# A change to a kernel

A Trainium2 kernel in Tile for eight cores. Each change is traced through the code before it is run; then its result is given, and at the end why.

## The inputs

From the reference program:

~~~python
D_MODEL = 1024
BATCH = 1
SEQ = 512
DEPTH = 2
N_META = 16
CHUNK = 64
PAD = CHUNK - N_META
N_MIXERS = 2
RMS_EPS = 1e-6
RET_HEADS = 4
RET_DK = 256
RET_DV = 512
RET_QK = RET_HEADS * RET_DK
RET_V = RET_HEADS * RET_DV
RET_IN = 2 * RET_QK + 2 * RET_V
ROPE_BASE = 10000.0
DN_HEADS = 8
DN_DK = 128
DN_DV = 256
DN_QK = DN_HEADS * DN_DK
DN_V = DN_HEADS * DN_DV
DN_CONV_CH = 2 * DN_QK + DN_V
DN_IN = DN_CONV_CH + DN_V + 2 * DN_HEADS
CONV_K = 4
FFN_HIDDEN = ((8 * D_MODEL + 3 * 256 - 1) // (3 * 256)) * 256
N_RET_LAYERS = (DEPTH + 1) // 2
N_DN_LAYERS = DEPTH // 2
kernel_name = "hybrid_retention_gated_deltanet_meta"
_drawn_inputs = setup_float32
def setup_float32(seed: int = 0) -> dict:
    key = jax.random.key(0)
    ks = jax.random.split(key, 20)
    f32 = jnp.float32
    nrm = lambda k, shape, fan_in: jax.random.normal(k, shape, f32) * (fan_in ** -0.5)
    gain = lambda k, shape: 1.0 + 0.02 * jax.random.normal(k, shape, f32)
    dt = jnp.exp(jax.random.uniform(ks[9], (N_DN_LAYERS, DN_HEADS), f32)
                 * (math.log(0.1) - math.log(0.001)) + math.log(0.001))
    return {
        "x": jax.random.normal(ks[0], (BATCH, SEQ, D_MODEL), f32),
        "meta_tokens": jax.random.normal(ks[1], (N_META, D_MODEL), f32),
        "mix_norm_w": gain(ks[2], (DEPTH, D_MODEL)),
        "ffn_norm_w": gain(ks[3], (DEPTH, D_MODEL)),
        "ret_w_in": nrm(ks[4], (N_RET_LAYERS, D_MODEL, RET_IN), D_MODEL),
        "ret_gn_w": gain(ks[5], (N_RET_LAYERS, RET_DV)),
        "ret_w_out": nrm(ks[6], (N_RET_LAYERS, RET_V, D_MODEL), RET_V),
        "dn_w_in": nrm(ks[7], (N_DN_LAYERS, D_MODEL, DN_IN), D_MODEL),
        "dn_conv_w": nrm(ks[8], (N_DN_LAYERS, CONV_K, DN_CONV_CH), CONV_K),
        "dn_a_log": jnp.log(jax.random.uniform(ks[10], (N_DN_LAYERS, DN_HEADS), f32, 1.0, 16.0)),
        "dn_dt_bias": dt + jnp.log(-jnp.expm1(-dt)),
        "dn_norm_w": gain(ks[11], (N_DN_LAYERS, DN_DV)),
        "dn_w_out": nrm(ks[12], (N_DN_LAYERS, DN_V, D_MODEL), DN_V),
        "ffn_w_gate": nrm(ks[13], (DEPTH, D_MODEL, FFN_HIDDEN), D_MODEL),
        "ffn_w_up": nrm(ks[14], (DEPTH, D_MODEL, FFN_HIDDEN), D_MODEL),
        "ffn_w_down": nrm(ks[15], (DEPTH, FFN_HIDDEN, D_MODEL), FFN_HIDDEN),
        "final_norm_w": gain(ks[16], (D_MODEL,)),
    }
def setup_float32(seed=0):
    import zlib
    import numpy as np
    out = dict(_drawn_inputs(seed))
    spreads = {}
    factors = {'ffn_norm_w': 3.005, 'ret_gn_w': 3.975, 'dn_norm_w': 6.46, 'final_norm_w': 2.86}
    for name, (base, spread) in spreads.items():
        noise = np.random.default_rng([zlib.crc32(name.encode()), seed]).standard_normal(out[name].shape)
        drawn = base * np.exp(spread * noise) if base else spread * noise
        out[name] = __import__('jax').numpy.asarray(drawn.astype(out[name].dtype))
    for name, factor in factors.items():
        out[name] = (out[name] * factor).astype(out[name].dtype)
    return out
def setup_inputs():
    return {k: jnp.asarray(v).astype(jnp.bfloat16) for k, v in setup_float32(0).items()}
~~~

## The kernel

This version passes the check below. Parts that the changes do not touch are left out, as marked.

~~~python
import ml_dtypes
import numpy as np
import concourse.bass as bass
import concourse.tile as tile
from concourse import mybir
F32 = mybir.dt.float32
BF16 = mybir.dt.bfloat16
F16 = mybir.dt.float16
ALU = mybir.AluOpType
ACT = mybir.ActivationFunctionType
AX = mybir.AxisListType
P = 128
D = 1024
NTOK = 528
C = 88
G = 3
T = 2 * C
NCH = 6
EPS = 1e-6
GROUPS = [list(range(8))]
ORDER = "0424343441431304042001303030123010112110310132301322011201222132002012333100201200011222313331312122222000103131202102012010200031211101012301102333201202310201220102102120012010120312023310210021201120121212120120242021120010021211321112002222211100041202212012022401"
def input_shard_spec():
    w8 = ("core_a", "core_b", "hbm")
    return {
        "ret_w_out": (None, None, w8),
        "dn_w_out": (None, None, w8),
        "ffn_w_gate": (None, None, w8),
        "ffn_w_up": (None, None, w8),
        "ffn_w_down": (None, None, w8),
        "ffn_norm_w": (None, w8),
        "final_norm_w": (w8,),
        "dn_a_log": (None, w8),
        "dn_dt_bias": (None, w8),
    }
def _tables():
# ... lines 36 to 63 left out
def kernel(tc, ins, outs):
# ... lines 65 to 75 left out
    with ExitStack() as es:
        E = mybir.EngineType
        es.enter_context(tc.manual_schedule(engines={E.PE, E.DVE, E.Activation, E.Pool}))
        _Build(tc, ins, outs, consts, es).run()
class _Clock:
    LAT = 180.0
    def __init__(self):
        self.free = {"PE": 0.0, "DVE": 0.0, "ACT": 0.0, "POOL": 0.0, "DMA": 0.0}
        self.wrote = {}
        self.last = 0.0
    @staticmethod
    def key(ap):
        return ap.tensor.name
    def send(self, src, dst, nbytes):
        go = max(self.free["POOL"], self.wrote[src][1] + self.LAT) + 50
        self.free["POOL"] = go
        self.free["DMA"] = max(self.free["DMA"], go + 370) + (nbytes * 2.85 if nbytes > 64 else 16)
        arrived = self.free["DMA"] + 350
        self.wrote[dst] = ("DMA", arrived)
        return arrived
    def load(self, after, dst, ns):
        pass
    def store(self, src, ns):
        pass
    def op(self, eng, cost, reads, writes):
        t = self.free[eng]
        for k in reads:
            e, w = self.wrote.get(k, (eng, 0.0))
            t = max(t, w if e == eng else w + self.LAT)
        end = t + cost
        self.free[eng] = end
        for k in writes:
            self.wrote[k] = (eng, end)
        self.last = max(self.last, end)
        return end
def _free(ap):
    n = 1
    for d in ap.shape[1:]:
        n *= d
    return n
class _Engine:
    def __init__(self, clk, name, eng):
        self._clk, self._name, self._eng = clk, name, eng
    def __getattr__(self, op):
        fn = getattr(self._eng, op)
        clk, name = self._clk, self._name
        def call(*args, **kw):
            aps = [a for a in list(args) + list(kw.values()) if hasattr(a, "tensor")]
            out = kw.get("out", args[0] if args else None)
            reads = [clk.key(a) for a in aps if a is not out]
            writes = [clk.key(out)] + ([clk.key(kw["accum_out"])] if "accum_out" in kw else [])
            n = _free(out) if op != "tensor_reduce" else max(_free(a) for a in aps)
            if name == "DVE":
                half = op == "tensor_tensor" and all(a.dtype in (BF16, F16) for a in aps)
                rate = {"tensor_copy": 0.26 if out.dtype == F16 else 1.05, "tensor_tensor_scan": 1.93}.get(op, 1.05)
                cost = 62 + n * (0.52 if half else rate) + (60 if op == "scalar_tensor_tensor" else 0)
            elif name == "ACT":
                cost = 100 + 0.7 * n + (80 if hasattr(kw.get("scale", 1), "tensor") else 0)
            else:
                cost = 660 if kw.get("op") == ALU.pow else 90 + 2.3 * n
            clk.op(name, cost, reads, writes)
            ins_ = fn(*args, **kw)
# ... lines 138 to 141 left out
class _Build:
    def __init__(self, tc, ins, outs, consts, es):
        self.tc, self.nc, self.ins, self.out = tc, tc.nc, ins, outs[0]
        self.clk = _Clock()
        self.V = _Engine(self.clk, "DVE", tc.nc.vector)
        self.A = _Engine(self.clk, "ACT", tc.nc.scalar)
# ... lines 148 to 150 left out
        pool = lambda name, bufs, **kw: es.enter_context(tc.tile_pool(name=name, bufs=bufs, **kw))
        self.cp = pool("const", 1)
        self.wp = pool("weights", 1)
        self.rp = pool("recv", 1)
        self.st = pool("state", 1)
        self.lane = pool("lane", 1)
        self.tmp = pool("tmp", 2)
        self.sm = pool("small", 4)
        self.psp = pool("psp", 6, space=bass.MemoryType.PSUM)
        self.pop = pool("pop", 1, space=bass.MemoryType.PSUM)
    def u(self, pool, shape, dt, name):
        return pool.tile(shape, dt, name=name, tag=name)
    def L(self, g, shape, dt, name, slot=None):
        return self.lane.tile(shape, dt, name=f"{name}{g}", tag=f"{slot or name}_{g}")
    def X(self, shape, dt, name):
        return self.tmp.tile(shape, dt, name=name, tag=name)
    def S(self, shape, name, dt=F32):
        return self.sm.tile(shape, dt, name=name, tag=name)
    def PS(self, shape, name, dt=F32):
        return self.psp.tile(shape, dt, name=name, tag="ps")
    def mm(self, out, lhsT, rhs, start, stop):
        per = 4 if rhs.dtype == F32 else 1
        self.clk.op(
            "PE", max(_free(out), 40) * per / 2.1 + 4, [_Clock.key(lhsT), _Clock.key(rhs)], [_Clock.key(out)]
        )
        self.nc.tensor.matmul(out, lhsT, rhs, start=start, stop=stop)
    def tp(self, out, src, ident):
        self.clk.op("PE", _free(out) / 2.1 + 4, [_Clock.key(src)], [_Clock.key(out)])
        self.nc.tensor.transpose(out, src, ident)
    def load(self):
        nc, ins, u = self.nc, self.ins, self.u
        cp, wp = self.cp, self.wp
        rope_d, dec_d, f32_d, f16_d, bf_d, sel_d = self.consts
        ld = nc.sync.dma_start
        def late(ns, **kw):
            last, key = self.clk.last_dve
            self.hold(ld(**kw), last)
            self.clk.load(key, _Clock.key(kw["out"]), ns)
        la = nc.scalar.dma_start
        xall = wp.tile([C, NCH, D], BF16, name="xall", tag="late")
        x2d = ins["x"][0]
        pid = nc.sync.partition_id()
        head = nc.sync.snap(pid // 2)
        hpar = nc.sync.snap(pid % 2)
        la(out=xall[0:16, 0, :], in_=ins["meta_tokens"][:, :])
        la(out=xall[16:C, 0, :], in_=x2d[0:72, :])
        bfc = u(cp, [P, 2 * P], BF16, "bfc")
        nc.gpsimd.dma_start(out=bfc[:], in_=bf_d[:, :])
        la(out=xall[:, 1:2, :], in_=x2d[72:160, :].rearrange("(c p) d -> p c d", p=C))
        self.ident, self.ones = bfc[:, 0:P], bfc[:, P:2 * P]
        self.xall = xall
        rows0 = u(cp, [8, P], BF16, "rows0")
        nc.gpsimd.dma_start(out=rows0[:], in_=ins["mix_norm_w"][0].rearrange("(k p) -> k p", p=P))
        self.rows0 = rows0
        wr = ins["ret_w_in"][0].rearrange("(k p) c -> p k c", p=P)
        win = {i: wp.tile([P, 8, 256], BF16, name=f"win{i}", tag=f"win{i}") for i in (0, 2, 3)}
        self.win = win
        ld(out=win[0][:], in_=wr[:, :, bass.ds(head * 256 + hpar * 1024, 256)])
        ld(out=win[2][:], in_=wr[:, :, bass.ds(pid * 256 + 2048, 256)])
        ld(out=xall[:, 2:4, :], in_=x2d[160:336, :].rearrange("(c p) d -> p c d", p=C))
        ropet = u(cp, [P, 2, NTOK], F16, "ropet")
        ld(out=ropet[:], in_=rope_d[:, :].rearrange("p (a t) -> p a t", a=2))
        ld(out=win[3][:], in_=wr[:, :, bass.ds(pid * 256 + 4096, 256)])
        ld(out=xall[:, 4:6, :], in_=x2d[336:512, :].rearrange("(c p) d -> p c d", p=C))
        self.ropet = ropet
        self.slot = nc.vector.snap(nc.vector.partition_id() // 2 * 2)
        def load_misc():
            dect = u(cp, [C, C + NTOK], F32, "dect")
            late(657, out=dect[:], in_=dec_d[bass.ds(head, 1)].rearrange("a p x -> (a p) x"))
            self.dect = dect
            sel = u(cp, [P, 8], F32, "sel")
            late(56, out=sel[:], in_=sel_d[bass.ds(pid, 1), :].rearrange("a x -> (a x)").partition_broadcast(P))
            self.sel = sel
        def load_rows():
            rows = u(cp, [24, P], BF16, "rows")
            late(
                112, out=rows[4:6, :],
# ... lines 228 to 241 left out
        def load_consts():
            f32c = u(cp, [P, 2 * C], F32, "f32c")
            late(273, out=f32c[:], in_=f32_d[:, :])
            f16c = u(cp, [C, 5, C], F16, "f16c")
            late(235, out=f16c[:], in_=f16_d[:, :].rearrange("p (a t) -> p a t", a=5))
            self.f16c = f16c
            self.ident32, self.strict_u = f32c[0:C, 0:C], f32c[0:C, C:2 * C]
        def load_xmine():
            xmine = u(cp, [C, NCH, P], BF16, "xmine")
            late(25, out=xmine[0:16, 0, :], in_=ins["meta_tokens"][:, bass.ds(pid * P, P)])
            late(110, out=xmine[16:C, 0, :], in_=x2d[0:72, bass.ds(pid * P, P)])
            late(
                700, out=xmine[:, 1:6, :], in_=x2d[72:512, bass.ds(pid * P, P)].rearrange("(c p) d -> p c d", p=C)
            )
            self.xmine = xmine
        self.wout, self.wgu, self.wdn = [], [], []
        def load_out(l, key, hf):
            if hf == 0:
                self.wout.append(u(wp, [P, 16, P], BF16, f"wout{l}"))
            late(
                800,
                out=self.wout[l][:, 8 * hf:8 * hf + 8, :].rearrange("p (r a) c -> p r (a c)", a=2),
                in_=ins[key][0, 1024 * hf:1024 * hf + 1024].rearrange("(r p a) c -> p r (a c)", p=P, a=2),
            )
        def load_gu(l, i):
            if i == 0:
                self.wgu.append(wp.tile([P, 8, 2, 352], BF16, name=f"wgu{l}", tag="wgu0" if l == 0 else "late"))
            src = ins["ffn_w_up" if i // 2 else "ffn_w_gate"][l].rearrange("(k p) c -> p k c", p=P)
            k = slice(4 * (i % 2), 4 * (i % 2) + 4)
            late(1095, out=self.wgu[l][:, k, i // 2, :], in_=src[:, k, :])
        def load_dn(l, i):
            if i == 0:
                self.wdn.append(u(wp, [P, 8, 3, P], BF16, f"wdn{l}"))
            d = self.wdn[l]
            src = ins["ffn_w_down"][l].rearrange("(r q) c -> q r c", q=352)
            if i < 2:
                r = slice(4 * i, 4 * i + 4)
                late(
                    800,
                    out=d[:, r, 0:2, :].rearrange("p r a c -> p r (a c)"),
                    in_=src[0:256, r].rearrange("(p a) r c -> p r a c", a=2),
                )
            else:
                late(1100, out=d[0:96, :, 2, :], in_=src[256:352])
        wd = ins["dn_w_in"][0].rearrange("(k p) c -> p k c", p=P)
        def load_ba():
            wba = u(wp, [P, 8, 2], BF16, "wba")
            late(450, out=wba[:, :, 0:1], in_=wd[:, :, bass.ds(pid + 6144, 1)])
            late(450, out=wba[:, :, 1:2], in_=wd[:, :, bass.ds(pid + 6152, 1)])
            self.wba = wba
        def load_dn_in(i, hf):
            if hf == 0:
                self.wdq.append(wp.tile([P, 8, 2, P], BF16, name=f"wdq{i}", tag=f"win{i}"))
# ... lines 295 to 304 left out
        self.wdq = []
        def parts(key, need, n, step):
            return [(key if i == n - 1 else None, need if i == 0 else None, lambda i=i: step(i)) for i in range(n)]
        self.first_loads = [
# ... lines 309 to 314 left out
        self.late_loads = [
# ... lines 316 to 320 left out
            ("wba", None, load_ba),
            ("cdiag0", None, lambda: self.conv_diag(0)),
            ("cdiag1", None, lambda: self.conv_diag(1)),
            *parts(("wout", 1), None, 2, lambda i: load_out(1, "dn_w_out", i)),
            *parts(("wgu", 1), "xall", 4, lambda i: load_gu(1, i)),
            *parts(("wdn", 1), None, 3, lambda i: load_dn(1, i)),
        ]
    def setup(self):
        nc, u, cp, rp, st = self.nc, self.u, self.cp, self.rp, self.st
        nh = u(cp, [P, 8], F32, "neghalf")
        self.V.memset(nh[:], -0.5)
        ph = u(cp, [P, 8], F32, "poshalf")
        self.V.memset(ph[:], 0.5)
        self.neghalf, self.poshalf = nh, ph
        self.ones32 = u(cp, [C, P], F32, "ones32")
        self.V.memset(self.ones32[:], 1.0)
        self.zeros = u(cp, [P, C], F32, "zeros")
        self.V.memset(self.zeros[:], 0.0)
        self.hres = [u(st, [P, T], F32, f"h{g}") for g in range(G)]
        self.hs = [u(st, [P, T + 2], BF16, f"hs{g}") for g in range(G)]
        self.hd = [u(st, [P, 3, T], BF16, f"hd{g}") for g in range(G)]
        for g in range(G):
            self.V.memset(self.hs[g][:, T:T + 2], 0.0)
            self.V.memset(self.hd[g][96:P, 2, :], 0.0)
        self.zb = u(cp, [P, P], BF16, "zb")
        self.V.memset(self.zb[:], 0.0)
        self.pot = [self.pop.tile([P, 512], F32, name=f"pot{i}", tag=f"pot{i}") for i in range(2)]
        self.qkr = u(st, [P, 2, 2, NTOK], F16, "qkr")
        self.vall = u(st, [C, NCH, 256], F16, "vall")
        self.cin = u(st, [P, 4, 3 + NTOK], BF16, "cin")
        self.V.memset(self.cin[:, :, 0:3], 0.0)
        self.s32 = u(st, [P, 256], F32, "s32")
        self.V.memset(self.s32[:], 0.0)
        self.A.copy(self.s32[0:1, 0:1], self.s32[0:1, 0:1])
        sbf = u(st, [P, 256], BF16, "sbf0")
        self.V.memset(sbf[:], 0.0)
        self.cur = sbf
        self.colw = u(cp, [P, 24], F32, "colw")
        self.colw0 = u(cp, [P, 8], F32, "colw0")
        self.cdiag = u(cp, [P, 16, P], BF16, "cdiag")
        self.rv_s = [u(rp, [C, 8, 2], F32, f"rvs{g}") for g in range(G)]
        rv_h = [u(rp, [P, 8, T + 2], BF16, f"rvh_{g}") for g in range(G)]
        self.rv_h = [rv_h] * 4
        self.rv_f = [u(rp, [P, 8, 3, T], BF16, f"rvf_{g}") for g in range(G)]
        self.rv_o = [t[:, :, 0:2, :] for t in self.rv_f]
        shared = [t[:] for t in self.rv_s + rv_h + self.rv_f]
        self.cc = self.es.enter_context(
            self.tc.collective(replica_groups=GROUPS, shared_outs=shared, sems=10 * G)
        )
        self.sem_i = 0
        self.done = {}
    def columns(self):
        nc, u, cp = self.nc, self.u, self.cp
        colw = self.colw
        ps = self.PS([P, 24], "ps_rows", BF16)
        nc.tensor.transpose(ps[:], self.rows[:], self.ident[0:24, 0:24])
        self.V.tensor_copy(colw[:], ps[:])
# ... lines 378 to 387 left out
    def conv_diag(self, half):
        for j in range(8 * half, 8 * half + 8):
            self.V.tensor_scalar(
                self.cdiag[:, j, :], self.ident, self.colw[:, 8 + j:9 + j], None, op0=ALU.mult
            )
    def gather(self, dst, src):
        s = self.cc.sems[self.sem_i]
        self.sem_i += 1
        pat = {2: "R p a -> S p R a", 3: "R p a b -> S p R a b"}[len(src.shape)]
        inc = self.cc.remote_dma_broadcast_einops(dst, src, remote_sem=s, repeat=pat)
        self.cc.wait_inc(s, inc, acquire=[dst])
        self.arrive = self.clk.send(_Clock.key(src), _Clock.key(dst), _free(src) * (2 if src.dtype == BF16 else 4))
    def flag(self, key):
        self.done[key] = 1
    def hold(self, dma, other):
        self.tc.add_manual_dep(
            dma.ins, other.ins.name,
            mybir.DependencyInfo(mybir.DependencyClass.Sync, mybir.DependencyReason.DATA),
            reason="keeps the DMA queues short while the exchanges run",
        )
    def b2(self, ap, n=C):
        return ap.unsqueeze(1).to_broadcast([C, 2, n])
    def rsqrt(self, dst, src, n, mul, eps, nm):
        t = self.S([C, n], nm + "_t")
        self.V.tensor_scalar(t[:], src, mul, eps, op0=ALU.mult, op1=ALU.add)
        self.Q.tensor_tensor(dst, t[:], self.neghalf[0:C, 0:n], op=ALU.pow)
    def diag(self, g, col):
        dg = self.L(g, [C, 2, C], BF16, "dg")
        self.V.tensor_tensor(
            dg[:], self.b2(self.ident[0:C, 0:C]), col.unsqueeze(2).to_broadcast([C, 2, C]), op=ALU.mult
        )
        return dg
    def bcast_rows(self, dg, nm):
        pb = self.PS([P, T], nm + "_pb")
        for c in range(2):
            self.mm(pb[:, c * C:(c + 1) * C], self.ones[0:C, :], dg[:, c, :], True, True)
        return pb
    def proj(self, w, xn, nm):
        ps = self.PS([P, 2, T], "pj_" + nm)
        for m in range(2):
            for k in range(8):
                self.mm(ps[:, m, :], w(k, m), xn[:, k, :], k == 0, k == 7)
            if m == 0:
                yield "go"
        return ps
    def silu2(self, ps, out):
        t = self.X([P, 2, T], BF16, "th")
        tt = t[0:ps.shape[0], 0:ps.shape[1], :] if len(ps.shape) == 3 else t[0:ps.shape[0], 0, :]
        self.A.activation(tt, ps, ACT.Tanh, scale=0.5)
        self.V.scalar_tensor_tensor(out, tt, 1.0, ps, op0=ALU.add, op1=ALU.mult)
    def squares(self, g, src):
        n = src.shape[1]
        sq = self.L(g, [P, 2, T], BF16, "sq")
        self.A.activation(sq[:, 0:n, :], src, ACT.Square)
        return sq[:, 0:n, :]
    def sq_cols(self, sq, nm):
        n = sq.shape[1]
        pc = self.PS([C, 2], "pc_" + nm)
        for c in range(2):
            for m in range(n):
                self.mm(pc[:, c:c + 1], sq[:, m, c * C:(c + 1) * C], self.ones[:, 0:1], m == 0, m == n - 1)
        return pc
    def gate_mul(self, g, po, sg, gw):
        og = self.L(g, [P, 2, T], F32, "og")
        for m in range(2):
            self.V.scalar_tensor_tensor(
                og[:, m, :], po[:, m, :], gw[:, m:m + 1], sg[:, m, :], op0=ALU.mult, op1=ALU.mult
            )
        return og
    def gate_send(self, g, og, dg):
        pb = self.bcast_rows(dg, "or")
        snd = self.L(g, [P, 2, T], BF16, "osend")
        self.V.tensor_tensor(
            snd[:], og[:], pb[:].unsqueeze(1).to_broadcast([P, 2, T]), op=ALU.mult
        )
        self.gather(self.rv_o[g], snd[:])
    def out_psum(self, i):
        return self.pot[i % 2][:, 0:2 * T].rearrange("p (m t) -> p m t", m=2)
    def pulses(self):
        while True:
            for _ in range(4):
                self.nc.tensor.matmul(self.pot[0][:, 384:512], self.zb[:], self.zb[:], start=True, stop=True)
            yield
    def wait_for(self, key):
        while key not in self.done:
            yield "poll"
    def x_scale(self, g):
        ss = self.S([C, 2], "ss0")
        for c in range(2):
            junk = self.X([C, D], BF16, "junk")
            self.A.activation(junk[:], self.xall[:, 2 * g + c, :], ACT.Square, accum_out=ss[:, c:c + 1])
        s = self.L(g, [C, 2], F32, "s0")
        self.rsqrt(s[:], ss[:], 2, 1.0 / D, EPS, "n0")
        return s, self.L(g, [C, 2, C], BF16, "xdg")
    def x_diag(self, s, dg):
        self.V.tensor_tensor(
            dg[:], self.b2(self.ident[0:C, 0:C]), s[:].unsqueeze(2).to_broadcast([C, 2, C]), op=ALU.mult
        )
    def x_cols(self, g, right):
        xn = self.L(g, [P, 8, T], BF16, "xn")
        for hf in range(2):
            for c in range(2):
# ... lines 490 to 497 left out
                self.V.tensor_tensor(
                    xn[:, 4 * hf:4 * hf + 4, c * C:(c + 1) * C], pt[:],
                    self.colw0[:, 4 * hf:4 * hf + 4].unsqueeze(2).to_broadcast([P, 4, C]), op=ALU.mult,
                )
        if g == G - 1:
            self.flag("xall")
        return xn
    def rope(self, x, dst, g):
        cs = self.ropet[:, 0, g * T:(g + 1) * T].unsqueeze(1).to_broadcast([P, 2, T])
        sn = self.ropet[:, 1, g * T:(g + 1) * T].unsqueeze(1).to_broadcast([P, 2, T])
        a = self.X([P, 2, T], F16, "ra")
        b = self.X([P, 2, T], F16, "rb")
        self.V.tensor_tensor(a[:], x[:], cs, op=ALU.mult)
        self.V.tensor_tensor(b[:], x[:], sn, op=ALU.mult)
        self.V.tensor_tensor(dst[:, 0, :], a[:, 0, :], b[:, 1, :], op=ALU.subtract)
        self.V.tensor_tensor(dst[:, 1, :], a[:, 1, :], b[:, 0, :], op=ALU.add)
    def stage_a0(self, g):
        nc, win, qkr, vall = self.nc, self.win, self.qkr, self.vall
        raw = g == 0
        yield ("at", [3300, 7900, 11300][g])
        if raw:
            xn = self.x_cols(g, lambda c: self.ident[0:C, 0:C])
            s, dg = self.x_scale(g)
# ... lines 521 to 525 left out
        yield ("at", 5300)
        pq = (yield from self.proj(lambda k, m: win[0][:, k, m * P:(m + 1) * P], xn, "q"))
        if raw:
            self.x_diag(s, dg)
            pb = self.bcast_rows(dg, "xb")
            sb = self.L(g, [P, T], F32, "sb", "eg")
            self.A.copy(sb[:], pb[:])
            row = sb[:].unsqueeze(1).to_broadcast([P, 2, T])
        rx = self.X([P, 2, T], F16, "rx")
        if raw:
            self.V.tensor_tensor(rx[:], pq[:], row, op=ALU.mult)
        else:
            self.A.copy(rx[:], pq[:])
        snd = self.L(g, [P, 2, T], BF16, "osend")
        self.rope(rx, snd[:].bitcast(F16), g)
        self.gather(self.rv_o[g], snd[:])
        if g == G - 1:
            self.flag(("win", 0))
        yield ("at", 6700)
        pv = self.PS([C, 2, 256], "pv")
        for c in range(2):
            for k in range(8):
                self.mm(pv[:, c, :], xn[:, k, c * C:(c + 1) * C], win[2][:, k, :], k == 0, k == 7)
            if c == 0:
                yield "go"
        if raw:
            for c in range(2):
                self.A.activation(vall[:, c, :], pv[:, c, :], ACT.Copy, scale=s[:, c:c + 1])
        else:
            self.A.copy(vall[:, 2 * g:2 * g + 2, :], pv[:])
        if g == G - 1:
            self.flag(("win", 2))
        yield ("at", 10200)
        sg = self.L(g, [P, 2, T], BF16, "sg")
        pg = (yield from self.proj(lambda k, m: win[3][:, k, m::2], xn, "g"))
        if raw:
            gs = self.L(g, [P, 2, T], BF16, "gs0", "cvv")
            self.V.tensor_tensor(gs[:], pg[:], row, op=ALU.mult)
            pg = gs
        self.silu2(pg[:], sg[:])
        if g == G - 1:
            self.flag(("win", 3))
        yield
        self.V.tensor_copy(
            qkr[:, :, :, g * T:(g + 1) * T],
            self.rv_o[g][:, bass.ds(self.slot, 2), :, :].bitcast(F16),
        )
# ... lines 573 to 613 left out
        sq = self.squares(g, po)
        self.flag("columns")
        yield
        yield from self.wait_for("colw")
        pc = self.sq_cols(sq, "o0")
        cs = self.S([C, 2], "ocs")
# ... lines 620 to 626 left out
        )
        tot = self.S([C, 2], "otot")
        self.V.tensor_reduce(tot[:], tm[:].rearrange("p r c -> p c r"), axis=AX.X, op=ALU.add)
        r = self.S([C, 2], "orr")
        self.rsqrt(r[:], tot[:], 2, 1.0 / 512, EPS, "on")
        dg = self.diag(g, r[:])
        yield
        self.gate_send(g, og, dg)
        yield
    def post(self, g, pm, wcol, e):
        nc, hres, snd = self.nc, self.hres, self.hs[g]
        self.V.tensor_tensor(hres[g][:], pm[:], hres[g][:], op=ALU.add)
        sq = self.squares(g, hres[g][:].unsqueeze(1))
        self.A.activation(snd[:, 0:T], hres[g][:], ACT.Copy, scale=wcol)
        yield
        pc = self.sq_cols(sq, "h")
        self.V.tensor_copy(snd[0:C, T:T + 2], pc[:])
        self.gather(self.rv_h[e][g][:], snd[:])
    def scale_col(self, g, e):
        rv = self.rv_h[e][g]
        tot = self.S([C, 2], "ntot")
        self.V.tensor_reduce(
            tot[:], rv[0:C, :, T:T + 2].rearrange("p r c -> p c r"), axis=AX.X, op=ALU.add
        )
        s = self.S([C, 2], "ns")
        self.rsqrt(s[:], tot[:], 2, 1.0 / D, EPS, "nn")
        return s
    def norm_in(self, g, e):
        s = self.scale_col(g, e)
        dg = self.diag(g, s[:])
        yield
        pb = self.bcast_rows(dg, "nb")
        sb = self.X([P, T], BF16, "sb")
        self.A.copy(sb[:], pb[:])
        xn = self.L(g, [P, 8, T], BF16, "xn")
        self.V.tensor_tensor(
            xn[:], self.rv_h[e][g][:, :, 0:T], sb[:].unsqueeze(1).to_broadcast([P, 8, T]), op=ALU.mult
        )
        yield
        return xn
    def stage_b(self, l, g):
        nc = self.nc
# ... lines 669 to 675 left out
        pm = self.PS([P, T], "pmb")
# ... lines 677 to 681 left out
        yield
    def gate_half(self, g, pg, sb, name):
        p, n = pg.shape[0], _free(pg) // T
        shape = [p, n, T]
        row = sb[0:p, :].unsqueeze(1).to_broadcast(shape)
        gs = self.L(g, shape, BF16, name + "g", "cvv")
        self.V.tensor_tensor(gs[:], pg, row, op=ALU.mult)
        th = self.X(shape, BF16, name + "t")
        self.A.activation(th[:], gs[:], ACT.Tanh, scale=0.5)
        sg = self.X(shape, BF16, name + "s")
        self.A.activation(sg[:], th[:], ACT.Copy, scale=0.5, bias=0.5)
        return gs, sg, row
    def stage_c(self, l, g):
        yield from self.wait_for(("wgu", l))
        w, hd, rv = self.wgu[l], self.hd[g], self.rv_h[2 * l][g]
        xr = rv[:, :, 0:T]
        s = self.scale_col(g, 2 * l)
        dg = self.diag(g, s[:])
        pg = (yield from self.proj(lambda k, m: w[:, k, 0, m:256:2], xr, "fg"))
        yield "go"
        pb = self.bcast_rows(dg, "nb")
        sb = self.L(g, [P, T], F32, "sb", "eg")
        self.A.copy(sb[:], pb[:])
        pu = (yield from self.proj(lambda k, m: w[:, k, 1, m:256:2], xr, "fu"))
        gs, sg, row = self.gate_half(g, pg[:], sb, "fa")
        us = self.L(g, [P, 2, T], BF16, "us", "cqk")
        self.V.tensor_tensor(us[:], pu[:], row, op=ALU.mult)
        self.V.tensor_tensor(gs[:], gs[:], sg[:], op=ALU.mult)
        self.V.tensor_tensor(hd[:, 0:2, :], gs[:], us[:], op=ALU.mult)
        yield "go"
        p2 = self.PS([96, 2, T], "f2")
        for u_ in range(2):
            for k in range(8):
                self.mm(p2[:, u_, :], w[:, k, u_, 256:352], xr[:, k, :], k == 0, k == 7)
            if u_ == 0:
                yield "go"
        n2 = self.X([96, 2, T], BF16, "n2")
        self.V.tensor_tensor(n2[:], p2[:], sb[0:96, :].unsqueeze(1).to_broadcast([96, 2, T]), op=ALU.mult)
        t2 = self.X([96, T], BF16, "t2")
        self.A.activation(t2[:], n2[:, 0, :], ACT.Tanh, scale=0.5)
        s2 = self.X([96, T], BF16, "s2")
        self.A.activation(s2[:], t2[:], ACT.Copy, scale=0.5, bias=0.5)
        a2 = self.X([96, T], BF16, "a2")
        self.V.tensor_tensor(a2[:], n2[:, 0, :], n2[:, 1, :], op=ALU.mult)
        self.V.tensor_tensor(hd[0:96, 2, :], a2[:], s2[:], op=ALU.mult)
        self.gather(self.rv_f[g][:], hd[:])
        yield
    def stage_d(self, l, g):
        yield from self.wait_for(("wdn", l))
        pm = self.PS([P, T], "pmd")
        i = 0
        for r in range(8):
            for m in range(3):
                kk = P if m < 2 else 96
                self.mm(pm[:], self.wdn[l][0:kk, r, m, :], self.rv_f[g][0:kk, r, m, :], i == 0, i == 23)
                i += 1
            if r in (2, 5):
                yield "go"
        yield from self.post(g, pm, self.colw[:, 0:1] if l == 0 else self.colw[:, 3:4], 2 * l + 1)
        yield
    def stage_a1(self, g):
        nc, L, S, PS, b2, mm = self.nc, self.L, self.S, self.PS, self.b2, self.mm
        wdq, cin = self.wdq, self.cin
        xn = yield from self.norm_in(g, 1)
        for key in (("wdq", 0), ("wdq", 1), ("wdq", 2), "wba", "consts"):
            yield from self.wait_for(key)
        p0 = (yield from self.proj(lambda k, m: wdq[0][:, k, m, :], xn, "qk"))
        self.A.copy(cin[:, 0:2, 3 + g * T:3 + (g + 1) * T], p0[:])
        pba = PS([C, 2, 2], "pba")
# ... lines 751 to 782 left out
        def conv(pr, dst):
            pcv = PS([P, 2, T], "pcv")
            for m in range(2):
                for t in range(4):
                    j = 2 * pr + m
                    mm(pcv[:, m, :], self.cdiag[:, 4 * j + t, :], cin[:, j, g * T + t:g * T + t + T], t == 0, t == 3)
            self.silu2(pcv[:], dst[:])
# ... lines 790 to 792 left out
        sq = self.squares(g, qk[:])
# ... lines 794 to 825 left out
        nt = L(g, [C, 2, 2, C], F16, "nt")
# ... lines 827 to 843 left out
        self.A.copy(nn[:], ptn[:])
        def masked(eng, src, k, nm):
            o = L(g, [C, 2, C], F16, "mk_" + nm)
            eng.tensor_tensor(o[:], src, b2(self.f16c[:, k, :]), op=ALU.mult)
            return o
# ... lines 849 to 865 left out
        def square(a, at, i):
            pp = PS([C, 2, 2, C], "pp")
            for c in range(2):
                mm(pp[:, c, 0, :], at(c), a(c), True, True)
                mm(pp[:, c, 1, :], a(c), at(c), True, True)
            pn = L(g, [C, 2, 2, C], F16, f"pn{i}")
            self.A.copy(pn[:], pp[:])
            return pn
        def grow(lt, rhs, add, slot, both=True):
            y, x = add
            py = PS([C, 2, C], "py")
# ... lines 877 to 953 left out
        sq = self.squares(g, po)
        og = self.gate_mul(g, po, sg, self.dnh)
        yield "go"
        pc = self.sq_cols(sq, "o1")
# ... lines 958 to 965 left out
        yield
    def stage_out(self, g):
        nc, out = self.nc, self.out
        rv = self.rv_h[3][g]
        s = self.scale_col(g, 3)
        yield "go"
        for c in range(2):
            ch = 2 * g + c
            pt = self.PS([C, 8, P], "pto", BF16)
            for k in range(8):
                self.tp(pt[:, k, :], rv[:, k, c * C:(c + 1) * C], self.ident)
            if c == 0:
                ob = self.L(g, [C, D], BF16, "ob", "xn")
            elif g < 2:
                ob = self.X([C, D], BF16, "junk")
            else:
                ob = self.st.tile([C, D], BF16, name="obl", tag="qkr")
            self.V.tensor_scalar(
                ob[:, 0:512], pt[:, 0:4, :].rearrange("p a b -> p (a b)"), s[:, c:c + 1], None, op0=ALU.mult
            )
            self.A.activation(
                ob[:, 512:1024], pt[:, 4:8, :].rearrange("p a b -> p (a b)"), ACT.Copy, scale=s[:, c:c + 1]
            )
            self.clk.store(_Clock.key(ob[:]), 524)
            if ch == 0:
                nc.sync.dma_start(out=out[0, 0:72, :], in_=ob[16:C, :])
            else:
                o0 = ch * C - 16
                nc.sync.dma_start(out=out[0, o0:o0 + C, :], in_=ob[:])
        yield
    def group(self, g):
        yield
        yield from self.stage_a0(g)
        for l in range(2):
            if l == 1:
                yield from self.stage_a1(g)
            yield from self.stage_b(l, g)
            yield from self.stage_c(l, g)
            yield from self.stage_d(l, g)
        yield from self.stage_out(g)
# ... lines 1006 to 1049 left out
~~~

## The check

Each version is built for the chip and then run in the instruction-level simulator with its race detector on. The run must end, and the outputs must be finite and agree with the reference within bounds. A version can fail by a data race, a semaphore race, a deadlock, NaN or inf, wrong values, a read of memory that it has not written, or a refusal by the build. The simulator fills memory that was never written with NaN and refuses most reads of bytes that still belong to an earlier tile. Tile gives a tile its slot at its first write; tiles of one tag take their slots in the order in which the code first writes them, while other ready work may be reordered; a deadlock over slots is found when the kernel is built.

## Change 1, to the kernel above

~~~diff
--- before.py
+++ after.py
@@ -18,14 +18,12 @@
 NCH = 6
 EPS = 1e-6
 GROUPS = [list(range(8))]
-ORDER = "0424343441431304042001303030123010112110310132301322011201222132002012333100201200011222313331312122222000103131202102012010200031211101012301102333201202310201220102102120012010120312023310210021201120121212120120242021120010021211321112002222211100041202212012022401"
+ORDER = "302444444400033310403333312014001204111021011033202021221023312131203020321210001221001303221121113100022033221301120120300000310102220321010211112012022220310213023012021010102012010323101213212401201421212012121342144201202023212010010220120141211122222000110110222121102022"
 def input_shard_spec():
     w8 = ("core_a", "core_b", "hbm")
     return {
         "ret_w_out": (None, None, w8),
         "dn_w_out": (None, None, w8),
-        "ffn_w_gate": (None, None, w8),
-        "ffn_w_up": (None, None, w8),
         "ffn_w_down": (None, None, w8),
         "ffn_norm_w": (None, w8),
         "final_norm_w": (w8,),
@@ -128,6 +126,8 @@
             if name == "DVE":
                 half = op == "tensor_tensor" and all(a.dtype in (BF16, F16) for a in aps)
                 rate = {"tensor_copy": 0.26 if out.dtype == F16 else 1.05, "tensor_tensor_scan": 1.93}.get(op, 1.05)
+                if op == "tensor_scalar" and out.dtype == BF16:
+                    rate = 0.26
                 cost = 62 + n * (0.52 if half else rate) + (60 if op == "scalar_tensor_tensor" else 0)
             elif name == "ACT":
                 cost = 100 + 0.7 * n + (80 if hasattr(kw.get("scale", 1), "tensor") else 0)
@@ -162,8 +162,8 @@
         return pool.tile(shape, dt, name=name, tag=name)
     def L(self, g, shape, dt, name, slot=None):
         return self.lane.tile(shape, dt, name=f"{name}{g}", tag=f"{slot or name}_{g}")
-    def X(self, shape, dt, name):
-        return self.tmp.tile(shape, dt, name=name, tag=name)
+    def X(self, shape, dt, name, tag=None):
+        return self.tmp.tile(shape, dt, name=name, tag=tag or name)
     def S(self, shape, name, dt=F32):
         return self.sm.tile(shape, dt, name=name, tag=name)
     def PS(self, shape, name, dt=F32):
@@ -192,6 +192,7 @@
         pid = nc.sync.partition_id()
         head = nc.sync.snap(pid // 2)
         hpar = nc.sync.snap(pid % 2)
+        hid = nc.sync.snap(pid * 19 // 7 * 128)
         la(out=xall[0:16, 0, :], in_=ins["meta_tokens"][:, :])
         la(out=xall[16:C, 0, :], in_=x2d[0:72, :])
         bfc = u(cp, [P, 2 * P], BF16, "bfc")
@@ -213,6 +214,7 @@
         ld(out=win[3][:], in_=wr[:, :, bass.ds(pid * 256 + 4096, 256)])
         ld(out=xall[:, 4:6, :], in_=x2d[336:512, :].rearrange("(c p) d -> p c d", p=C))
         self.ropet = ropet
+        self.id16 = u(cp, [P, P], F16, "id16")
         self.slot = nc.vector.snap(nc.vector.partition_id() // 2 * 2)
         def load_misc():
             dect = u(cp, [C, C + NTOK], F32, "dect")
@@ -265,24 +267,33 @@
             )
         def load_gu(l, i):
             if i == 0:
-                self.wgu.append(wp.tile([P, 8, 2, 352], BF16, name=f"wgu{l}", tag="wgu0" if l == 0 else "late"))
+                self.wgu.append(wp.tile([P, 8, 2, 384], BF16, name=f"wgu{l}", tag="wgu0" if l == 0 else "late"))
             src = ins["ffn_w_up" if i // 2 else "ffn_w_gate"][l].rearrange("(k p) c -> p k c", p=P)
             k = slice(4 * (i % 2), 4 * (i % 2) + 4)
-            late(1095, out=self.wgu[l][:, k, i // 2, :], in_=src[:, k, :])
+            late(1190, out=self.wgu[l][:, k, i // 2, :], in_=src[:, k, bass.ds(hid, 384)])
         def load_dn(l, i):
             if i == 0:
                 self.wdn.append(u(wp, [P, 8, 3, P], BF16, f"wdn{l}"))
             d = self.wdn[l]
-            src = ins["ffn_w_down"][l].rearrange("(r q) c -> q r c", q=352)
-            if i < 2:
-                r = slice(4 * i, 4 * i + 4)
+            src = ins["ffn_w_down"][l]
+            def rows(r0, n, q0, q1):
+                first = 19 * r0 // 7 * P
+                v = src[first:first + 384 * n]
+                return v.rearrange("(r q) c -> q r c", q=384)[q0:q1]
+            def pair(ns, r0, n):
                 late(
-                    800,
-                    out=d[:, r, 0:2, :].rearrange("p r a c -> p r (a c)"),
-                    in_=src[0:256, r].rearrange("(p a) r c -> p r a c", a=2),
+                    ns,
+                    out=d[:, r0:r0 + n, 0:2, :].rearrange("p r a c -> p r (a c)"),
+                    in_=rows(r0, n, 0, 256).rearrange("(p a) r c -> p r a c", a=2),
                 )
+            if i == 0:
+                pair(200, 0, 1)
+                pair(600, 1, 3)
+            elif i == 1:
+                pair(800, 4, 4)
             else:
-                late(1100, out=d[0:96, :, 2, :], in_=src[256:352])
+                late(400, out=d[:, 1:3, 2, :], in_=rows(1, 2, 256, 384))
+                late(800, out=d[:, 4:8, 2, :], in_=rows(4, 4, 256, 384))
         wd = ins["dn_w_in"][0].rearrange("(k p) c -> p k c", p=P)
         def load_ba():
             wba = u(wp, [P, 8, 2], BF16, "wba")
@@ -327,6 +338,8 @@
         ]
     def setup(self):
         nc, u, cp, rp, st = self.nc, self.u, self.cp, self.rp, self.st
+        self.zb = u(cp, [P, P], BF16, "zb")
+        self.V.memset(self.zb[:], 0.0)
         nh = u(cp, [P, 8], F32, "neghalf")
         self.V.memset(nh[:], -0.5)
         ph = u(cp, [P, 8], F32, "poshalf")
@@ -341,9 +354,6 @@
         self.hd = [u(st, [P, 3, T], BF16, f"hd{g}") for g in range(G)]
         for g in range(G):
             self.V.memset(self.hs[g][:, T:T + 2], 0.0)
-            self.V.memset(self.hd[g][96:P, 2, :], 0.0)
-        self.zb = u(cp, [P, P], BF16, "zb")
-        self.V.memset(self.zb[:], 0.0)
         self.pot = [self.pop.tile([P, 512], F32, name=f"pot{i}", tag=f"pot{i}") for i in range(2)]
         self.qkr = u(st, [P, 2, 2, NTOK], F16, "qkr")
         self.vall = u(st, [C, NCH, 256], F16, "vall")
@@ -359,11 +369,11 @@
         self.colw0 = u(cp, [P, 8], F32, "colw0")
         self.cdiag = u(cp, [P, 16, P], BF16, "cdiag")
         self.rv_s = [u(rp, [C, 8, 2], F32, f"rvs{g}") for g in range(G)]
-        rv_h = [u(rp, [P, 8, T + 2], BF16, f"rvh_{g}") for g in range(G)]
-        self.rv_h = [rv_h] * 4
+        self.rv_t = [u(rp, [P, 8, 2 * P + 4], BF16, f"rvh_{g}") for g in range(G)]
+        self.rv_h = [t[:, :, 0:T + 2] for t in self.rv_t]
         self.rv_f = [u(rp, [P, 8, 3, T], BF16, f"rvf_{g}") for g in range(G)]
         self.rv_o = [t[:, :, 0:2, :] for t in self.rv_f]
-        shared = [t[:] for t in self.rv_s + rv_h + self.rv_f]
+        shared = [t[:] for t in self.rv_s + self.rv_t + self.rv_f]
         self.cc = self.es.enter_context(
             self.tc.collective(replica_groups=GROUPS, shared_outs=shared, sems=10 * G)
         )
@@ -474,8 +484,8 @@
     def x_scale(self, g):
         ss = self.S([C, 2], "ss0")
         for c in range(2):
-            junk = self.X([C, D], BF16, "junk")
-            self.A.activation(junk[:], self.xall[:, 2 * g + c, :], ACT.Square, accum_out=ss[:, c:c + 1])
+            junk = self.cdiag[0:C, 8 * c:8 * c + 8, :].rearrange("p a b -> p (a b)")
+            self.A.activation(junk, self.xall[:, 2 * g + c, :], ACT.Square, accum_out=ss[:, c:c + 1])
         s = self.L(g, [C, 2], F32, "s0")
         self.rsqrt(s[:], ss[:], 2, 1.0 / D, EPS, "n0")
         return s, self.L(g, [C, 2, C], BF16, "xdg")
@@ -505,8 +515,8 @@
     def rope(self, x, dst, g):
         cs = self.ropet[:, 0, g * T:(g + 1) * T].unsqueeze(1).to_broadcast([P, 2, T])
         sn = self.ropet[:, 1, g * T:(g + 1) * T].unsqueeze(1).to_broadcast([P, 2, T])
-        a = self.X([P, 2, T], F16, "ra")
-        b = self.X([P, 2, T], F16, "rb")
+        a = self.X([P, 2, T], F16, "ra", "fat")
+        b = self.X([P, 2, T], F16, "rb", "fas")
         self.V.tensor_tensor(a[:], x[:], cs, op=ALU.mult)
         self.V.tensor_tensor(b[:], x[:], sn, op=ALU.mult)
         self.V.tensor_tensor(dst[:, 0, :], a[:, 0, :], b[:, 1, :], op=ALU.subtract)
@@ -531,7 +541,7 @@
             sb = self.L(g, [P, T], F32, "sb", "eg")
             self.A.copy(sb[:], pb[:])
             row = sb[:].unsqueeze(1).to_broadcast([P, 2, T])
-        rx = self.X([P, 2, T], F16, "rx")
+        rx = self.X([P, 2, T], F16, "rx", "n2")
         if raw:
             self.V.tensor_tensor(rx[:], pq[:], row, op=ALU.mult)
         else:
@@ -542,24 +552,26 @@
         if g == G - 1:
             self.flag(("win", 0))
         yield ("at", 6700)
-        pv = self.PS([C, 2, 256], "pv")
-        for c in range(2):
-            for k in range(8):
-                self.mm(pv[:, c, :], xn[:, k, c * C:(c + 1) * C], win[2][:, k, :], k == 0, k == 7)
-            if c == 0:
-                yield "go"
+        pv = (yield from self.proj(lambda k, m: win[2][:, k, m * P:(m + 1) * P], xn, "v"))
+        vf = self.L(g, [P, 2, T], F16, "vf", "cvv")
         if raw:
-            for c in range(2):
-                self.A.activation(vall[:, c, :], pv[:, c, :], ACT.Copy, scale=s[:, c:c + 1])
+            self.V.tensor_copy(self.id16[:], self.ident)
+            self.V.tensor_tensor(vf[:], pv[:], row, op=ALU.mult)
         else:
-            self.A.copy(vall[:, 2 * g:2 * g + 2, :], pv[:])
+            self.A.copy(vf[:], pv[:])
+        yield "go"
+        pvt = self.PS([C, 2, 2, P], "pvt", F16)
+        for c in range(2):
+            for m in range(2):
+                self.tp(pvt[:, c, m, :], vf[:, m, c * C:(c + 1) * C], self.id16[:])
+        self.A.copy(vall[:, 2 * g:2 * g + 2, :], pvt[:].rearrange("p c m q -> p c (m q)"))
         if g == G - 1:
             self.flag(("win", 2))
         yield ("at", 10200)
         sg = self.L(g, [P, 2, T], BF16, "sg")
         pg = (yield from self.proj(lambda k, m: win[3][:, k, m::2], xn, "g"))
         if raw:
-            gs = self.L(g, [P, 2, T], BF16, "gs0", "cvv")
+            gs = self.L(g, [P, 2, T], BF16, "gs0", "cqk")
             self.V.tensor_tensor(gs[:], pg[:], row, op=ALU.mult)
             pg = gs
         self.silu2(pg[:], sg[:])
@@ -633,6 +645,22 @@
         yield
         self.gate_send(g, og, dg)
         yield
+    def post_out(self, g, pm):
+        hres = self.hres[g]
+        self.V.tensor_tensor(hres[:], pm[:], hres[:], op=ALU.add)
+        hw = self.X([P, T], BF16, "hw", "t2")
+        self.A.activation(hw[:], hres[:], ACT.Copy, scale=self.colw[:, 3:4])
+        sq = self.squares(g, hres[:].unsqueeze(1))
+        yield
+        pt = self.PS([C, 2, P], "pto", BF16)
+        for c in range(2):
+            self.tp(pt[:, c, :], hw[:, c * C:(c + 1) * C], self.ident)
+        pc = self.sq_cols(sq, "h")
+        snd = self.L(g, [C, 2 * P + 4], BF16, "tsend", "nt")
+        self.A.copy(snd[:, 0:2 * P], pt[:].rearrange("p a b -> p (a b)"))
+        self.V.tensor_copy(snd[:, 2 * P:].bitcast(F32), pc[:])
+        self.gather(self.rv_t[g][0:C], snd[:])
+        yield
     def post(self, g, pm, wcol, e):
         nc, hres, snd = self.nc, self.hres, self.hs[g]
         self.V.tensor_tensor(hres[g][:], pm[:], hres[g][:], op=ALU.add)
@@ -641,18 +669,15 @@
         yield
         pc = self.sq_cols(sq, "h")
         self.V.tensor_copy(snd[0:C, T:T + 2], pc[:])
-        self.gather(self.rv_h[e][g][:], snd[:])
-    def scale_col(self, g, e):
-        rv = self.rv_h[e][g]
+        self.gather(self.rv_h[g], snd[:])
+    def scale_col(self, parts):
         tot = self.S([C, 2], "ntot")
-        self.V.tensor_reduce(
-            tot[:], rv[0:C, :, T:T + 2].rearrange("p r c -> p c r"), axis=AX.X, op=ALU.add
-        )
+        self.V.tensor_reduce(tot[:], parts.rearrange("p r c -> p c r"), axis=AX.X, op=ALU.add)
         s = self.S([C, 2], "ns")
         self.rsqrt(s[:], tot[:], 2, 1.0 / D, EPS, "nn")
         return s
     def norm_in(self, g, e):
-        s = self.scale_col(g, e)
+        s = self.scale_col(self.rv_h[g][0:C, :, T:T + 2])
         dg = self.diag(g, s[:])
         yield
         pb = self.bcast_rows(dg, "nb")
@@ -660,7 +685,7 @@
         self.A.copy(sb[:], pb[:])
         xn = self.L(g, [P, 8, T], BF16, "xn")
         self.V.tensor_tensor(
-            xn[:], self.rv_h[e][g][:, :, 0:T], sb[:].unsqueeze(1).to_broadcast([P, 8, T]), op=ALU.mult
+            xn[:], self.rv_h[g][:, :, 0:T], sb[:].unsqueeze(1).to_broadcast([P, 8, T]), op=ALU.mult
         )
         yield
         return xn
@@ -693,9 +718,9 @@
         return gs, sg, row
     def stage_c(self, l, g):
         yield from self.wait_for(("wgu", l))
-        w, hd, rv = self.wgu[l], self.hd[g], self.rv_h[2 * l][g]
+        w, hd, rv = self.wgu[l], self.hd[g], self.rv_h[g]
         xr = rv[:, :, 0:T]
-        s = self.scale_col(g, 2 * l)
+        s = self.scale_col(rv[0:C, :, T:T + 2])
         dg = self.diag(g, s[:])
         pg = (yield from self.proj(lambda k, m: w[:, k, 0, m:256:2], xr, "fg"))
         yield "go"
@@ -709,35 +734,35 @@
         self.V.tensor_tensor(gs[:], gs[:], sg[:], op=ALU.mult)
         self.V.tensor_tensor(hd[:, 0:2, :], gs[:], us[:], op=ALU.mult)
         yield "go"
-        p2 = self.PS([96, 2, T], "f2")
+        p2 = self.PS([P, 2, T], "f2")
         for u_ in range(2):
             for k in range(8):
-                self.mm(p2[:, u_, :], w[:, k, u_, 256:352], xr[:, k, :], k == 0, k == 7)
+                self.mm(p2[:, u_, :], w[:, k, u_, 256:384], xr[:, k, :], k == 0, k == 7)
             if u_ == 0:
                 yield "go"
-        n2 = self.X([96, 2, T], BF16, "n2")
-        self.V.tensor_tensor(n2[:], p2[:], sb[0:96, :].unsqueeze(1).to_broadcast([96, 2, T]), op=ALU.mult)
-        t2 = self.X([96, T], BF16, "t2")
+        n2 = self.X([P, 2, T], BF16, "n2")
+        self.V.tensor_tensor(n2[:], p2[:], sb[:].unsqueeze(1).to_broadcast([P, 2, T]), op=ALU.mult)
+        t2 = self.X([P, T], BF16, "t2")
         self.A.activation(t2[:], n2[:, 0, :], ACT.Tanh, scale=0.5)
-        s2 = self.X([96, T], BF16, "s2")
+        s2 = self.X([P, T], BF16, "s2")
         self.A.activation(s2[:], t2[:], ACT.Copy, scale=0.5, bias=0.5)
-        a2 = self.X([96, T], BF16, "a2")
+        a2 = self.X([P, T], BF16, "a2")
         self.V.tensor_tensor(a2[:], n2[:, 0, :], n2[:, 1, :], op=ALU.mult)
-        self.V.tensor_tensor(hd[0:96, 2, :], a2[:], s2[:], op=ALU.mult)
+        self.V.tensor_tensor(hd[:, 2, :], a2[:], s2[:], op=ALU.mult)
         self.gather(self.rv_f[g][:], hd[:])
         yield
     def stage_d(self, l, g):
         yield from self.wait_for(("wdn", l))
         pm = self.PS([P, T], "pmd")
-        i = 0
-        for r in range(8):
-            for m in range(3):
-                kk = P if m < 2 else 96
-                self.mm(pm[:], self.wdn[l][0:kk, r, m, :], self.rv_f[g][0:kk, r, m, :], i == 0, i == 23)
-                i += 1
-            if r in (2, 5):
+        tiles = [(r, m) for r in range(8) for m in range(2 if r in (0, 3) else 3)]
+        for i, (r, m) in enumerate(tiles):
+            self.mm(pm[:], self.wdn[l][:, r, m, :], self.rv_f[g][:, r, m, :], i == 0, i == 21)
+            if i in (7, 14):
                 yield "go"
-        yield from self.post(g, pm, self.colw[:, 0:1] if l == 0 else self.colw[:, 3:4], 2 * l + 1)
+        if l == 1:
+            yield from self.post_out(g, pm)
+            return
+        yield from self.post(g, pm, self.colw[:, 0:1], 1)
         yield
     def stage_a1(self, g):
         nc, L, S, PS, b2, mm = self.nc, self.L, self.S, self.PS, self.b2, self.mm
@@ -966,32 +991,19 @@
         yield
     def stage_out(self, g):
         nc, out = self.nc, self.out
-        rv = self.rv_h[3][g]
-        s = self.scale_col(g, 3)
+        rv = self.rv_t[g]
+        s = self.scale_col(rv[0:C, :, 2 * P:].bitcast(F32))
         yield "go"
         for c in range(2):
             ch = 2 * g + c
-            pt = self.PS([C, 8, P], "pto", BF16)
-            for k in range(8):
-                self.tp(pt[:, k, :], rv[:, k, c * C:(c + 1) * C], self.ident)
-            if c == 0:
-                ob = self.L(g, [C, D], BF16, "ob", "xn")
-            elif g < 2:
-                ob = self.X([C, D], BF16, "junk")
-            else:
-                ob = self.st.tile([C, D], BF16, name="obl", tag="qkr")
-            self.V.tensor_scalar(
-                ob[:, 0:512], pt[:, 0:4, :].rearrange("p a b -> p (a b)"), s[:, c:c + 1], None, op0=ALU.mult
-            )
-            self.A.activation(
-                ob[:, 512:1024], pt[:, 4:8, :].rearrange("p a b -> p (a b)"), ACT.Copy, scale=s[:, c:c + 1]
-            )
+            ob = self.L(g, [C, 8, P], BF16, f"ob{c}", ["xn", "osend"][c])
+            self.V.tensor_scalar(ob[:], rv[0:C, :, c * P:(c + 1) * P], s[:, c:c + 1], None, op0=ALU.mult)
             self.clk.store(_Clock.key(ob[:]), 524)
             if ch == 0:
-                nc.sync.dma_start(out=out[0, 0:72, :], in_=ob[16:C, :])
+                nc.sync.dma_start(out=out[0, 0:72, :], in_=ob[16:C].rearrange("p a b -> p (a b)"))
             else:
                 o0 = ch * C - 16
-                nc.sync.dma_start(out=out[0, o0:o0 + C, :], in_=ob[:])
+                nc.sync.dma_start(out=out[0, o0:o0 + C, :], in_=ob[:].rearrange("p a b -> p (a b)"))
         yield
     def group(self, g):
         yield
~~~

### Trace

1. The diff in order.
   - `ORDER` is a new schedule string. The shard spec drops `ffn_w_gate` and `ffn_w_up`.
   - The cost model gets a `tensor_scalar` rate. `X` gains a `tag`.
   - New `hid` on the sync queue; new const tile `id16`.
   - `load_gu` widens to 384 columns; `load_dn` uses 384-row blocks.
   - `zb` memset moves up; the `hd[96:P]` memset goes.
   - `rv_h` becomes a view of `rv_t` [P,8,260].
   - `x_scale` junk moves into `cdiag`. `rope` and `rx` take tags `fat`, `fas`, `n2`.
   - V is projected transposed, then turned by PE through `pvt`. `vf` takes tag `cvv`, `gs0` takes `cqk`.
   - New `post_out`; `scale_col` takes an AP. The third FFN tile is 128 rows; `stage_d` runs 22 matmuls.
   - `stage_out` scales rows directly; tags `xn` and `osend`.

2. Is the uneven FFN split complete? FFN_HIDDEN = (8959 // 768) * 256 = 2816 = 22 tiles of 128. `pid * 19 // 7` for pid 0..7 gives 0, 2, 5, 8, 10, 13, 16, 19. Widths are 2, 3, 3, 2, 3, 3, 3, 3, which sum to 22. Cores 0 and 3 load a third tile that their neighbours own. The last access is 2432 + 384 = 2816, exactly in bounds. With the shard entries gone, gate and up carry all 2816 columns on each core, which `bass.ds(hid, 384)` needs. Register division by 7 is not the `// 2` of the neighbouring lines; no printed line refuses it, and the Trainium skill does not say. This remains as a small build risk.

3. Does `wdn` match? `rows(0,1,..)` starts at 0. `rows(1,3,..)` starts at 256, with r = 1, 2, 3 at 256, 640, 1024, which are tiles 2, 5, 8. `rows(4,4,..)` starts at 1280, with blocks at 1280, 1664, 2048, 2432, which are tiles 10, 13, 16, 19. Third tiles are loaded for r = 1..2 and 4..7. `tiles` uses `range(2 if r in (0, 3) else 3)`, so the unloaded third tiles of 0 and 3 are not read. The count is 2*2 + 6*3 = 22, the last index 21 carries stop, and index 0 carries start. The `(p a)` interleave pairs row 2p+a with gate column `m:256:2`, and the third tile is straight on both sides. All partitions of `hd[:, 2, :]` are written before its gather, so the removed memset leaves no unwritten rows. This closes.

4. PSUM shapes. `p2` [128,2,176] F32 is 1408 bytes, `pvt` F16 is 1024 bytes, and the new `pto` is 512 bytes: one bank each. `pvt`, `vf` and `id16` are all F16, and the Trainium skill's PSUM page has transposes write the input dtype uncast. Each output row of 128 two-byte elements is a unit-step even run starting on a 4-byte boundary, so the two-slot word writes land correctly. The four transposes share a bank without accumulating.

5. Is V the same? `proj` puts channel m*128+q on partition q. Transposing `vf[:, m, c*C:(c+1)*C]` gives [88,128] at `pvt[:, c, m, :]`, and `(m q)` restores the 256 columns of `vall`. In group 0 the factor `row` is the per-token scale that `s[:, c:c+1]` applied before. One PSUM input meets one SBUF input, which VectorE allows.

6. Could group 1 transpose before `id16` exists? Only group 0 writes it. In `ORDER` the first zeros stand at 1, 7, 8, 9, 14, 16, 24. If a digit is one trip, group 0's seventh trip makes the copy at position 24, where group 1 has had two trips (13, 22) and group 2 two (2, 23). Those two cover the bare yield and the first `("at", ...)`. `run` is partly left out; on the printed text the write precedes the reads.

7. Does the junk in `cdiag` destroy convolution weights? `x_scale` writes columns 8c..8c+7, [88,1024], exactly the view. `conv_diag` must come after the last `x_scale`. It reads `colw`, filled by `columns`, and stands in `late_loads` beside `wba`, ahead of `wgu1`, which needs "xall". Lines 316 to 320, where the `wdq` loads reusing `win` slots may stand, are left out. `wdq` reuses tags `win0` and `win2`, whose flags are raised only by group 2 in `stage_a0`, after its `xn`. The printed lines give no reordering the other way; Tile orders the overlapping writes in code order. A residual risk stays here.

8. Can a remote core overwrite `rv_t` while it is being read? The riskiest exchange is the last. A core reaches `self.gather(self.rv_t[g][0:C], snd[:])` only after `stage_d` read `rv_f` from all eight. Each core sends `hd` after `pg`, `pu`, `p2` and `scale_col` have consumed `rv_h[g]`, because all feed `hd`. So every reader is finished. Earlier rounds keep the same chain. Gathers per group remain 10 (q, rv_s, two gate sends, two rv_f, four rv_h), matching `sems=10 * G`. `shared` now lists the full `rv_t` tiles.

9. Is the last message read as written? `snd` is [88,260] BF16, so the two-dim pattern applies. Columns 0..255 are two transposed chunks. Columns 256..259 as F32 are two sums at byte 512, 4-byte aligned; the row pitch of 520 bytes is also divisible by 4. The reader slices the same `2 * P:` and bitcasts [88,8,4] to [88,8,2]. `hw` holds the `colw[:, 3:4]` factor per feature before the transpose; `ob` [C,8,128] flattens r*128+q in feature order. Out rows 0..71 take `ob[16:C]`, then `ch * C - 16` as before.

10. Slots. `fat`, `fas`, `n2` and `t2` have two buffers; `rope` and the FFN tail hold theirs across no yield. `hw` is held across one yield in `post_out`, leaving the other buffer for a `t2` of another group. Only three holders at once could block, and nothing printed shows that. `vf` dies at the `vall` copy, `gs0` at `silu2`, and `nt` and `osend` before the last stage of their group.

11. Space. Growth is 3*1344 (osend) + 3*1312 (rv_t) + 1024 (wgu0) + 256 (id16) = 9248 bytes. `late` stays at 12288, since xall is 6*1024*2. Freed are junk 4096 and ra, rb, rx 4224, or 8320. The net is about 0.9 KiB; the full total cannot be formed.

12. Weighing. No certain fault was found. The riskiest new access is the remote write of `rv_t`, closed by the all-core `rv_f` exchange ahead of `post_out`. Remaining doubts are the division by 7, the unseen late-load order and the slight space growth. The forecast is a pass.

Verdict before the run: it passes the check (chance of passing: 85 in 100).

### Result

The version produced NaN or inf.

~~~text
concourse.bass_interp.WorkerFailure: Worker process crashed during simulation: 2 (exit code 1), 4 (exit code 1), 5 (exit code 1)
Worker 2 raised bass_rust.NonfiniteError: tsend0_2785 has 3 nan elements, 0.013111888111888112%
(The other workers' errors are in this exception's `raised`, and on stderr.)
~~~

## Trying a fix

Worker 2 reports `tsend0_2785` with 3 NaN elements; 0.0131 percent of the tile's 88*260 = 22880 BF16 elements is those 3. `post_out` stores two F32 sums per row through `snd[:, 2 * P:].bitcast(F32)`, and `self.gather(self.rv_t[g][0:C], snd[:])` reads the same bytes as BF16. A sum's low half is mantissa bits; when its bits 7 to 14 are all ones and its low seven bits are not all zero, it is a BF16 NaN. The 176 low halves make a few such hits likely, though every sum is finite. The bitcast store set this off. A possible repair is sums finite in the dtype sent: BF16 sums, as `post` sends. F16 sent as BF16 in `osend` is safe: finite F16 never has those eight bits all ones.

~~~diff
--- before.py
+++ after.py
@@ -370,5 +370,5 @@
         self.cdiag = u(cp, [P, 16, P], BF16, "cdiag")
         self.rv_s = [u(rp, [C, 8, 2], F32, f"rvs{g}") for g in range(G)]
-        self.rv_t = [u(rp, [P, 8, 2 * P + 4], BF16, f"rvh_{g}") for g in range(G)]
+        self.rv_t = [u(rp, [P, 8, 2 * P + 2], BF16, f"rvh_{g}") for g in range(G)]
         self.rv_h = [t[:, :, 0:T + 2] for t in self.rv_t]
         self.rv_f = [u(rp, [P, 8, 3, T], BF16, f"rvf_{g}") for g in range(G)]
@@ -657,7 +657,7 @@
             self.tp(pt[:, c, :], hw[:, c * C:(c + 1) * C], self.ident)
         pc = self.sq_cols(sq, "h")
-        snd = self.L(g, [C, 2 * P + 4], BF16, "tsend", "nt")
+        snd = self.L(g, [C, 2 * P + 2], BF16, "tsend", "nt")
         self.A.copy(snd[:, 0:2 * P], pt[:].rearrange("p a b -> p (a b)"))
-        self.V.tensor_copy(snd[:, 2 * P:].bitcast(F32), pc[:])
+        self.V.tensor_copy(snd[:, 2 * P:], pc[:])
         self.gather(self.rv_t[g][0:C], snd[:])
         yield
@@ -993,5 +993,5 @@
         nc, out = self.nc, self.out
         rv = self.rv_t[g]
-        s = self.scale_col(rv[0:C, :, 2 * P:].bitcast(F32))
+        s = self.scale_col(rv[0:C, :, 2 * P:])
         yield "go"
         for c in range(2):
~~~

Every element of the 258-column message is now a BF16 number written as such, and `scale_col` reduces the [88,8,2] BF16 view as the earlier rounds do. All 258 columns are written and `rv_t` shrinks with them. The sums are rounded to BF16, as they were in the passing kernel. The modelled send is 4 bytes shorter, which could shift a clock decision in left-out lines. A fault in the final stage may still have been hidden. Chance of passing: 89 in 100.

The patched version passed the check.

The run passes, so the message and its reader as BF16 values are cured; the four changed lines, in three hunks, were tested together, and the patched version was not run on a chip. It gives up the fp32 sums of the last exchange, which are rounded to BF16 again. One phrase of the try is too strong: "make a few such hits likely". With uniform bits, 254 of 65536 patterns over 176 halves give about 0.7.

## Why change 1 failed

The deciding rule is that a value counts as finite or not in the dtype in which the tile is taken, not in the one in which its bytes were written; it rests on the message, whose 3 elements and 0.0131 percent fit the tile's 22880 BF16 elements, and on the patch that passed. Before the change `post` protected these lines: `self.V.tensor_copy(snd[0:C, T:T + 2], pc[:])` converted each sum to BF16.

On a chip only the checker objects: a same-dtype copy moves the bytes, and `stage_out` reads them back with `.bitcast(F32)`.

The trace in hindsight. Step 9 went wrong. It settled "Is the last message read as written?" from alignment and matching slices: "The reader slices the same `2 * P:` and bitcasts". It never asked what the BF16 gather in between sees. The BF16 tile, the `.bitcast(F32)` write and the uncast `snd[:]` source were all printed.

Step 6 also miscounted `ORDER`. After `302` come seven 4s, so counted from 0 the first seven zeros stand at 1, 10, 11, 12, 17, 19, 27, the first two ones at 16 and 25, and the first two twos at 2 and 26. Group 0's seventh zero is still preceded by two digits of each other group, so that step's conclusion is unchanged.

To carry over. When a change packs fp32 values by bitcast into a BF16 tile that is then sent or read as BF16, check whether the low halves can form BF16 NaN or inf patterns, since the simulator judges elements in the dtype of the view through which they are read.
